# A change to a kernel

A Trainium2 kernel in raw Bass. Each change is traced through the code before it is run; then its result is given, and at the end why.

## The inputs

From the reference program:

~~~python
D_MODEL = 1024
BATCH = 1
SEQ = 512
DEPTH = 2
DEC_BATCH = 1
DEC_SEQ = 64
PAST_LEN = 128
CHUNK = 64
N_META = 16
N_AB = (DEPTH + 1) // 2
N_POOL = DEPTH // 2
A_HEADS = 4
A_DK = 128
A_DV = 128
A_KW = A_HEADS * A_DK
A_VW = A_HEADS * A_DV
B_HEADS = 4
B_DH = 128
B_QW = B_HEADS * B_DH
IDX_HEADS = 4
IDX_DIM = 64
TOPK_MAX = 256
Q_BLOCK = 128
MIX_W = A_VW + B_QW
IN_SPLITS = (A_KW, A_KW, A_VW, A_VW, B_QW, B_DH, B_DH, IDX_HEADS * IDX_DIM, IDX_DIM, IDX_HEADS)
IN_COLS = sum(IN_SPLITS)
ROPE_THETA = 500000.0
ROT_FRAC = 4
POOL_WINDOWS = (2, 4, 8, 16)
POOL_GROUP = D_MODEL // len(POOL_WINDOWS)
POOL_HIST = max(POOL_WINDOWS) - 1
D_FF = 2816
RMS_EPS = 1e-6
NEG_BIG = -1e30
kernel_name = 'hybrid_streaming_hgrn2_dsa_pool_step'
_drawn_inputs = setup_inputs
def setup_inputs(seed: int = 0) -> dict:
    key = jax.random.key(seed)
    ks = jax.random.split(key, 25)
    f32 = jnp.float32
    def nrm(k, shape, scale=1.0):
        return jax.random.normal(k, shape, f32) * scale
    def gain(k, shape):
        return 1.0 + 0.05 * jax.random.normal(k, shape, f32)
    return {
        'x_prompt': nrm(ks[0], (BATCH, SEQ, D_MODEL)),
        'x_sample': nrm(ks[1], (DEC_BATCH, DEC_SEQ, D_MODEL)),
        'cache_k': nrm(ks[2], (N_AB, DEC_BATCH, PAST_LEN, B_DH)),
        'cache_v': nrm(ks[3], (N_AB, DEC_BATCH, PAST_LEN, B_DH)),
        'cache_ki': nrm(ks[4], (N_AB, DEC_BATCH, PAST_LEN, IDX_DIM)),
        'state_hgrn': nrm(ks[5], (N_AB, DEC_BATCH, A_HEADS, A_DK, A_DV), 0.5),
        'state_pool': nrm(ks[6], (N_POOL, DEC_BATCH, POOL_HIST, D_MODEL)),
        'meta_tokens': nrm(ks[7], (N_META, D_MODEL)),
        'norm_ffn1': gain(ks[8], (DEPTH, D_MODEL)),
        'ffn1_wg': nrm(ks[9], (DEPTH, D_MODEL, D_FF), D_MODEL ** -0.5),
        'ffn1_wu': nrm(ks[10], (DEPTH, D_MODEL, D_FF), D_MODEL ** -0.5),
        'ffn1_wd': nrm(ks[11], (DEPTH, D_FF, D_MODEL), D_FF ** -0.5),
        'norm_mix': gain(ks[12], (DEPTH, D_MODEL)),
        'norm_ffn2': gain(ks[13], (DEPTH, D_MODEL)),
        'ffn2_wg': nrm(ks[14], (DEPTH, D_MODEL, D_FF), D_MODEL ** -0.5),
        'ffn2_wu': nrm(ks[15], (DEPTH, D_MODEL, D_FF), D_MODEL ** -0.5),
        'ffn2_wd': nrm(ks[16], (DEPTH, D_FF, D_MODEL), D_FF ** -0.5),
        'ab_w_in': nrm(ks[17], (N_AB, D_MODEL, IN_COLS), D_MODEL ** -0.5),
        'ab_w_out': nrm(ks[18], (N_AB, MIX_W, D_MODEL), MIX_W ** -0.5),
        'hgrn_lb_logits': nrm(ks[19], (N_AB, A_KW), 0.5),
        'hgrn_out_norm': gain(ks[20], (N_AB, A_VW)),
        'attn_q_norm': gain(ks[21], (N_AB, B_DH)),
        'attn_k_norm': gain(ks[22], (N_AB, B_DH)),
        'pool_w': nrm(ks[23], (N_POOL, len(POOL_WINDOWS), POOL_GROUP, POOL_GROUP), POOL_GROUP ** -0.5),
        'pool_scale': gain(ks[24], (N_POOL, D_MODEL)),
    }
def setup_inputs(seed=0):
    import zlib
    import numpy as np
    out = dict(_drawn_inputs(seed))
    spreads = {}
    factors = {'state_hgrn': 6.342,
     'hgrn_out_norm': 3.187,
     'attn_q_norm': 8.0,
     'norm_ffn2': 3.29,
     'pool_scale': 4.641}
    for name, (base, spread) in spreads.items():
        noise = np.random.default_rng([zlib.crc32(name.encode()), seed]).standard_normal(out[name].shape)
        drawn = base * np.exp(spread * noise) if base else spread * noise
        out[name] = __import__('jax').numpy.asarray(drawn.astype(out[name].dtype))
    for name, factor in factors.items():
        out[name] = (out[name] * factor).astype(out[name].dtype)
    return out
~~~

## The kernel

This version passes the check below. Parts that the changes do not touch are left out, as marked.

~~~python
from contextlib import ExitStack
import numpy as np
import concourse.bass as bass
from concourse import mybir
F32 = mybir.dt.float32
F16 = mybir.dt.float16
BF16 = mybir.dt.bfloat16
U32 = mybir.dt.uint32
AXIS_X = mybir.AxisListType.X
ACT = mybir.ActivationFunctionType
ALU = mybir.AluOpType
P = 128
# ... lines 13 to 17 left out
NT = N_PROMPT + N_SAMPLE
HALF = NT // 2
SMP0, TAIL0 = MAIN, MAIN + N_SAMPLE
DC = D_MODEL // P
FC = D_FF // P
HEADS, DH = 4, 128
IDX_HEADS, IDX_DIM = 4, 64
# ... lines 25 to 33 left out
FFN_UNITS = FC + DC
# ... lines 35 to 37 left out
QW = DC // 2 * P
STEP_W, MIX_W = 4 * QW, 7 * QW
WSLOT = 8 * QW
# ... lines 41 to 51 stand in the diff
VW = DH + IDX_HEADS
TILES = 5
ROWS = [P, P, P, P, N_SAMPLE + TAIL]
# ... lines 55 to 61 left out
LOAD0 = {0: 0, 1: FFN_UNITS, 2: FFN_UNITS + IN_UNITS}
LOAD0[3] = LOAD0[2] + FFN_UNITS
LOAD0[5] = LOAD0[3] + FFN_UNITS
# ... lines 65 to 67 left out
def build(nc, d):
    with ExitStack() as ctx:
        def sb(name, shape, dt=F32):
            return ctx.enter_context(nc.sbuf_tensor(name, shape, dt))
        def sem(name):
            return ctx.enter_context(nc.semaphore(name))
        resid = sb("resid", [P, DC, NT])
        BIG = 42240
# ... lines 76 to 87 left out
        wmax, _, wexp, wdown, wscale, wback = (scales[:, 72 + 2 * i:74 + 2 * i] for i in range(6))
# ... lines 89 to 101 left out
        ones = sb("ones", [P, P])
# ... lines 103 to 106 left out
        ARENA = BIG - PREP0
        arena = big[:, PREP0:BIG]
        W16_0 = ARENA - 2 * MIX_W
        w16 = arena[:, W16_0:ARENA].bitcast(F16).rearrange("p (b a n) -> p b a n", b=2, a=2)
        HN = (FC + 2) * NT
        hid_half = arena[:, 0:HN].rearrange("p (s n) -> p s n", n=HALF)
        hid = arena[:, 0:HN].rearrange("p (s n) -> p s n", n=NT)
# ... lines 114 to 121 stand in the diff
            top[0] += n
            assert top[0] <= ARENA, top[0]
            return arena[:, top[0] - n:top[0]]
# ... lines 125 to 130 left out
        w_out = arena[:, 0:OUT_UNITS * DC * P].rearrange("p (u n) -> p u n", u=OUT_UNITS)
# ... lines 132 to 141 left out
        probs = [x.rearrange("p (h n) -> p h n", h=HEADS)
                 for x in (eg[:, 0:HEADS * 528], arena[:, past_w_out:past_w_out + HEADS * 528])]
# ... lines 144 to 181 left out
        assert top[0] <= W16_0
# ... lines 183 to 186 left out
        ps = ctx.enter_context(nc.psum_tensor("ps", [P, 8, 512], F32))
        psf = ps[:, :, :].rearrange("p b n -> p (b n)")
        rnorm_all = psf[:, 6 * 512:6 * 512 + NT]
        junk = [work.bitcast(F16)[:, 0:DN_W], xop.rearrange("p a q c n -> p (a q c n)")[:, 0:DN_W]]
        hall = [ps[:, 7, 304 + part:305 + part] for part in range(2)]
        gall = ps[:, 7, 8:14]
        def wall(stage, u, b, step):
            if isinstance(u, int) and u < 2:
                bank = {0: 4 + b, 2: 3, 3: 7 - 4 * b, 5: 7 - 4 * b}[stage]
            elif step or isinstance(u, int) and u == FC:
                bank = 7 - b
            else:
                bank = 7 - 4 * b
            return ps[:, bank, 300 + b:301 + b]
        def top_half(ap):
# ... lines 202 to 210 left out
        wall_done = sem("wall_done")
        wexp_done, wdown_done = sem("wexp_done"), sem("wdown_done")
        wscale_done = sem("wscale_done")
        wback_done = sem("wback_done")
# ... lines 215 to 222 left out
        rows_done, mix_done, whigh1_done = sem("rows_done"), sem("mix_done"), sem("whigh1_done")
        wlow1_done = sem("wlow1_done")
        prod_done = [sem("prod_done%d" % b) for b in range(2)]
# ... lines 226 to 234 stand in the diff
        resid_done = sem("resid_done")
        square_done = sem("square_done")
        sumsq_zero = sem("sumsq_zero")
# ... lines 238 to 256 left out
        def _(sync):
# ... lines 258 to 268 left out
            def load_first(f):
                for b in range(2):
                    sync.wait_ge(wlow_done, f * FFN_UNITS + b + 1)
                    load(d["w_up"][f], b, b, STEP_W)
            def load_ffn(f, first=True):
                if first:
                    load_first(f)
                with sync.Fori(1, PAIRS) as i:
                    for b in range(2):
                        sync.wait_ge(wlow1_done, 2 * i + b - 1 + f * FC)
                        sync.wait_ge(mix_done, 2 * i + b - 1 + f * FC)
                        load(d["w_up"][f], 2 * i + b, b, STEP_W)
                with sync.Fori(0, DC // 2) as i:
                    for b in range(2):
                        sync.wait_ge(wlow_done, 2 * i + f * FFN_UNITS + FC + b + 1)
                        load(d["w_dn"][f], 2 * i + b, b, FC * P)
            load_ffn(0)
            for b in range(2):
                sync.wait_ge(wlow_done, FFN_UNITS + b + 1)
# ... lines 288 to 297 left out
            with sync.Fori(0, DC) as i:
                sync.wait_ge(resid_done, i + 2 + 5 * DC + 1)
                sync.dma_start(d["y"][:, bass.ds(i, 1), :], resid[:, bass.ds(i, 1), :]).then_inc(s["y_out"], 16)
            sync.wait_ge(s["y_out"], 16 * DC)
        @block.gpsimd
        def _(pool):
# ... lines 304 to 314 left out
            def mix_weights(stage, u, b):
                f = FFN_OF_STAGE[stage]
                if u < 2:
                    pool.wait_ge(rows_done, f * FFN_UNITS + u + 1)
                else:
                    pool.wait_ge(weights_in[b], 16 * ((u + LOAD0[stage]) // 2 + 1))
                    pool.wait_ge(wlow_done, f * FFN_UNITS + u + 1)
# ... lines 322 to 374 left out
            g.tensor_tensor(zf, gate_a, gate_b, ALU.add).then_inc(s["gate_logf"], 1)
# ... lines 376 to 417 left out
            for gi in POOL_SHARE:
                cs, step, k = slice(2 * gi, 2 * gi + 2), 1, 0
                src = ue[:, cs]
                while step < POOL_WINDOWS[gi]:
                    dst = (sums, sums2)[k % 2][:, cs]
                    lo = 2 * step - 1
# ... lines 424 to 434 left out
        def _(act):
# ... lines 436 to 459 left out
            def bound(stage, u, b, width=STEP_W, past_up=False):
                n = u + LOAD0[stage]
                f = FFN_OF_STAGE[stage]
                act.wait_ge(weights_in[b], 16 * ((n - b) // 2 + 1) if isinstance(n, int) else n * 8 + 16 - 8 * b)
                if isinstance(u, int) and u < 2:
                    out = wslot[:, b, STEP_W:WSLOT]
                else:
                    act.wait_ge(rows_done, u + f * FFN_UNITS)
                    out = junk[past_up][:, 0:width]
                a.activation(out, wslot[:, b, 0:width], ACT.Square, accum_out=wmax[:, b:b + 1]).then_inc(rows_done, 1)
            def step_high1(stage, u, b, slot_busy=True):
                f = FFN_OF_STAGE[stage]
                act.wait_ge(wscale_done, u + f * FFN_UNITS + 1)
                if not isinstance(u, int) or u >= 2:
                    act.wait_ge(prod_done[b], (u - b) // 2 * 7 + 7 * PAIRS * f if isinstance(u, int)
                                else (u - b) * 7 // 2 + 7 * PAIRS * f)
                elif slot_busy:
                    act.wait_ge(unit_done, DONE0[stage] - 2 + u + 2 + 1)
                a.activation(w16[:, b, 0, 0:3 * QW], wslot[:, b, QW:STEP_W], ACT.Copy, scale=wscale[:, b:b + 1]) \
                    .then_inc(whigh1_done, 1)
            def step_high2(stage, u, b):
                act.wait_ge(mix_done, u + FFN_OF_STAGE[stage] * FC + 1)
                a.activation(w16[:, b, 0, 3 * QW:MIX_W], wslot[:, b, STEP_W:WSLOT], ACT.Copy,
                             scale=wscale[:, b:b + 1]).then_inc(whigh_done, 1)
            def down_high(stage, u, b):
                f = FFN_OF_STAGE[stage]
                act.wait_ge(wscale_done, u + f * FFN_UNITS + 1)
                if isinstance(u, int) and u < FC + 2:
                    act.wait_ge(prod_done[b], 7 * PAIRS * (f + 1))
                else:
# ... lines 490 to 514 stand in the diff
                a.activation(hid16[:, c, 0], hid[:, c + 2], ACT.Copy, scale=hscale[:, part:part + 1]) \
                    .then_inc(hhigh_done, 1)
            X_FROM = [xf[:, 0:4, 0:HALF], xf[:, 4:8, 0:HALF], tf[:, 0], xf[:, 4:8, HALF:NT], tf[:, 1], tf[:, 2], tf[:, 3]]
            X_READY = [(x_scaled, 16, 0), (x_scaled, 16, 4), (x_mixed, 6, 0), (x_scaled, 16, 12), (x_mixed, 6, 2),
                       (x_mixed, 6, 4), (x_mixed4, 2, 0)]
            def x_highs(f, q):
                ready, each, first = X_READY[q]
                for k in range(2):
                    n = 2 * k + 2 if ready is x_scaled else k + 1
                    act.wait_ge(ready, each * f + first + n)
                    a.activation(xop[:, 0, q, 2 * k:2 * k + 2], X_FROM[q][:, 2 * k:2 * k + 2], ACT.Copy).then_inc(x_high, 1)
            def turn(stage, i, head=()):
# ... lines 527 to 549 stand in the diff
            def first_turn(stage):
                f = FFN_OF_STAGE[stage]
                x_highs(f, 0)
                if stage == 0:
                    step_high1(stage, 1, 1, False)
                x_highs(f, 1)
# ... lines 556 to 572 stand in the diff
                f = FFN_OF_STAGE[stage]
                first_turn(stage)
                with act.Fori(1, HEAD_PAIRS) as i:
                    turn(stage, i)
                turn(stage, HEAD_PAIRS)
                for i in range(HEAD_PAIRS + 1, PAIRS):
                    at = 3 * (i - HEAD_PAIRS - 1)
                    turn(stage, i, range(at, at + 3))
# ... lines 581 to 585 left out
                with act.Fori(0, DC // 2 - 2) as i:
# ... lines 587 to 591 left out
                down_high(stage, FFN_UNITS - 2, 0)
                bound(stage, FFN_UNITS - 1, 1, DN_W, True)
# ... lines 594 to 634 left out
            for n, dst in enumerate((kit, qit[:, 0], qit[:, 1])):
                act.wait_ge(unit_done, U + n + 1)
                a.activation(split(dst), halves(2 * (n % 2)), ACT.Copy).then_inc(s["raw_evac"], 1)
            for t in range(TILES):
                act.wait_ge(s["ai_mm"], t + 1)
                a.activation(va[0:ROWS[t], t], ps[0:ROWS[t], 4 + t % 2, :], ACT.Copy).then_inc(s["ai_evac"], 1)
            n = 0
            for t in range(TILES):
                for h in range(IDX_HEADS):
# ... lines 644 to 646 left out
                    bank = 4 + 2 * (n % 2)
                    a.activation(relu_sc[0:ROWS[t], n % 2, 0:WIDTH[t]],
                                 psf[0:ROWS[t], bank * 512:bank * 512 + WIDTH[t]], ACT.Relu,
                                 scale=IDX_DIM ** -0.5).then_inc(s["relu_done"], 1)
                    n += 1
            act.wait_ge(unit_done, U + 3 + 1)
            a.activation(split(kt), halves(2), ACT.Copy).then_inc(s["raw_evac"], 1)
# ... lines 654 to 661 left out
            for h in range(HEADS):
                act.wait_ge(unit_done, U + 8 + h + 1)
                a.activation(split(zf[:, h]), halves(2 * (h % 2)), ACT.Copy).then_inc(s["raw_evac"], 1)
# ... lines 665 to 668 left out
            a.activation(gate_a, gate_a, ACT.Ln, bias=ones[:, 0:1]).then_inc(s["gate_l1"], 1)
# ... lines 670 to 673 left out
            a.activation(rqs[:, 0:4], ps[:, 4, 0:16].rearrange("p (t h) -> p t h", t=4), ACT.Sqrt, bias=eps[:, 0:1],
                         scale=1.0 / DH)
            a.activation(rqs[0:ROWS[4], 4], ps[0:ROWS[4], 4, 16:20], ACT.Sqrt, bias=eps[0:ROWS[4], 0:1],
                         scale=1.0 / DH).then_inc(s["qroot_done"], 1)
# ... lines 678 to 714 left out
            for t in range(TILES):
# ... lines 716 to 718 left out
                a.activation(kd_tok[0:ROWS[t], t], ps[0:ROWS[t], 6 + t % 2, :], ACT.Copy).then_inc(s["kdt_evac"], 1)
# ... lines 720 to 735 left out
            a.activation(o_root[0:ROWS[4], 16:20], ps[0:ROWS[4], 0, 16:20], ACT.Sqrt, bias=eps[0:ROWS[4], 0:1],
                         scale=1.0 / DH).then_inc(s["oroot_done"], 1)
# ... lines 738 to 779 left out
        def _(dve):
# ... lines 781 to 813 left out
            def x_operands(stage):
# ... lines 815 to 823 left out
                def mix(t, k):
                    lo, hi = slice(2 * k, 2 * k + 2), slice(4 + 2 * k, 6 + 2 * k)
# ... lines 826 to 830 left out
                    v.tensor_tensor(tf[:, t, lo], left, right, ALU.subtract).then_inc(x_mixed, 1)
# ... lines 832 to 862 left out
            def add_one(base, c, b):
                dve.wait_ge(square_done, c + base + 1)
                dve.wait_ge(sumsq_done, c + base)
                v.tensor_tensor(square_sum[:, 0:NT], square_sum[:, 0:NT], square[:, b, :], ALU.add).then_inc(sumsq_done, 1)
            def add_squares(base, i, b):
                add_one(base, i + b, b)
            def update_chunk(stage, unit, c, b, factor):
                dve.wait_ge(unit_done, unit + 2 + 1)
                r = split(resid[:, bass.ds(c, 1), :].rearrange("p a n -> p (a n)"))
                v.scalar_tensor_tensor(r, halves(4 * b), factor, r, ALU.mult, ALU.add).then_inc(resid_done, 1)
# ... lines 873 to 879 left out
            def weight_scale(stage, u, b, step=True):
                n = u + FFN_OF_STAGE[stage] * FFN_UNITS + 1
                dve.wait_ge(wall_done, n + 1 if stage == 2 and isinstance(u, int) and u == 0 else n)
                v.tensor_scalar(wexp[:, b:b + 1].bitcast(U32), wall(stage, u, b, step).bitcast(U32), 1, EXPONENT,
                                ALU.logical_shift_right, ALU.bitwise_and).then_inc(wexp_done, 1)
                dve.wait_ge(wexp_done, n)
                v.tensor_scalar(wdown[:, b:b + 1], wexp[:, b:b + 1], 2.0 ** 51, TINY_ROOT, ALU.mult, ALU.max) \
                    .then_inc(wdown_done, 1)
                dve.wait_ge(wdown_done, n)
                v.reciprocal(wscale[:, b:b + 1], wdown[:, b:b + 1]).then_inc(wscale_done, 1)
            def weight_back(stage, u, b, inv=None):
# ... lines 891 to 893 left out
                v.tensor_scalar(wback[:, b:b + 1], wdown[:, b:b + 1], inv, None, ALU.mult).then_inc(wback_done, 1)
            def step_low1(stage, u, b):
                dve.wait_ge(whigh1_done, u + FFN_OF_STAGE[stage] * FC + 1)
                v.scalar_tensor_tensor(w16[:, b, 1, 0:3 * QW], wslot[:, b, QW:STEP_W], wscale[:, b:b + 1],
                                       w16[:, b, 0, 0:3 * QW], ALU.mult, ALU.subtract).then_inc(wlow1_done, 1)
            def step_low2(stage, u, b):
                dve.wait_ge(whigh_done, u + FFN_OF_STAGE[stage] * FFN_UNITS + 1)
                v.scalar_tensor_tensor(w16[:, b, 1, 3 * QW:MIX_W], wslot[:, b, STEP_W:WSLOT], wscale[:, b:b + 1],
                                       w16[:, b, 0, 3 * QW:MIX_W], ALU.mult, ALU.subtract).then_inc(wlow_done, 1)
            def down_low(stage, u, b):
                dve.wait_ge(whigh_done, u + FFN_OF_STAGE[stage] * FFN_UNITS + 1)
                v.scalar_tensor_tensor(w16[:, b, 1, 0:DN_W], wslot[:, b, 0:DN_W], wscale[:, b:b + 1],
                                       w16[:, b, 0, 0:DN_W], ALU.mult, ALU.subtract).then_inc(wlow_done, 1)
            def first_units(stage):
                for b in range(2):
                    weight_scale(stage, b, b)
# ... lines 910 to 935 stand in the diff
                dve.wait_ge(wback_done, 2 * i + f * FFN_UNITS + 2)
# ... lines 937 to 948 stand in the diff
            def ffn(stage, next_stage=None, last=False):
                f = FFN_OF_STAGE[stage]
                ix = inv_x[:, stage:stage + 1]
                def hidden_part(part):
                    pairs = slice(0, HEAD_PAIRS) if part == 0 else slice(HEAD_PAIRS, PAIRS)
# ... lines 954 to 964 left out
                def hidden_low(c, part):
                    dve.wait_ge(hhigh_done, c + FC * f + 1)
                    v.scalar_tensor_tensor(hid16[:, c, 1], hid[:, c + 2], hscale[:, part:part + 1], hid16[:, c, 0],
# ... lines 968 to 1033 stand in the diff
                weight_scale(stage, FC + 1, 1, step=False)
                hidden_scale(1)
                for c in range(HEAD, FC):
# ... lines 1037 to 1041 left out
                def down_update(u, c, b):
                    dve.wait_ge(wback_done, u + f * FFN_UNITS + 1)
                    dve.wait_ge(part_mm, c + DC * f + 1)
                    r = split(resid[:, bass.ds(c, 1), :].rearrange("p a n -> p (a n)"))
                    v.scalar_tensor_tensor(r, halves(4 * b), wback[:, b:b + 1], r, ALU.mult, ALU.add) \
# ... lines 1047 to 1049 left out
                    v.scalar_tensor_tensor(r, halves(4 * b + 2), wback_last[:, b:b + 1], r, ALU.mult, ALU.add) \
                        .then_inc(resid_done, 1)
                def down_turn(u, c, b, split_next=True, add=True):
# ... lines 1053 to 1081 left out
            v.memset(ones[:], 1.0).then_inc(ones_set, 1)
# ... lines 1083 to 1090 left out
            for c in range(DC):
# ... lines 1092 to 1094 left out
                v.tensor_tensor(square_sum[:, 0:NT], square_sum[:, 0:NT], square[:, c % 2, :], ALU.add).then_inc(sumsq_done, 1)
# ... lines 1096 to 1118 left out
            v.tensor_tensor(lb_shift, lb, lb_e, ALU.add).then_inc(s["lb_done"], 1)
            def rope(x, table, bank):
                link(v.tensor_tensor(x, x, ropes[:, 0], ALU.mult))
                link(v.tensor_tensor(split(act_out[:, 0, :]), halves(bank), split(ropes[:, 1]), ALU.mult))
                v.tensor_tensor(x, x, act_out[:, 0, :], ALU.add).then_inc(s["rope_done"], 1)
# ... lines 1124 to 1252 left out
            for h in range(HEADS + 1):
                if h < HEADS:
                    if h >= 2:
                        dve.wait_ge(s["ospread_mm"], h - 1)
                    v.tensor_tensor(o_diag[h % 2].rearrange("p (t n) -> p t n", t=TILES),
                                    ident[:].rearrange("p (a n) -> p a n", a=1).to_broadcast([P, TILES, P]),
                                    o_rnorm[:, h:20:HEADS].rearrange("p (t a) -> p t a", a=1)
                                    .to_broadcast([P, TILES, P]), ALU.mult).then_inc(s["odiag_done"], 1)
                if h:
                    g = act_out[:, (h - 1) % 2, :]
                    dve.wait_ge(s["ospread_mm"], h)
                    at = (4 + 2 * ((h - 1) % 2)) * 512
# ... lines 1265 to 1268 left out
            for t in range(TILES + 1):
# ... lines 1270 to 1279 left out
                for h in range(HEADS):
# ... lines 1281 to 1283 left out
                    bank = 2 * (h % 2)
# ... lines 1285 to 1297 left out
            def to_ue(c):
# ... lines 1299 to 1301 left out
                for lo, n, dst in ((0, MAIN, PP0), (TAIL0, TAIL, PP0 + MAIN), (SMP0, N_SAMPLE, PS0)):
                    v.scalar_tensor_tensor(ue[:, c, dst:dst + n], resid[:, c, lo:lo + n], gains[:, 4, c:c + 1],
                                           rnorm_all[:, lo:lo + n], ALU.mult, ALU.mult).then_inc(s["ue_done"], 1)
# ... lines 1305 to 1309 left out
            def window_sums(gi):
                cs, step, k = slice(2 * gi, 2 * gi + 2), 1, 0
                src = ue[:, cs]
                while step < POOL_WINDOWS[gi]:
                    dst = bufs[k % 2][:, cs]
                    lo = 2 * step - 1
# ... lines 1316 to 1348 left out
        def _(pe):
            mm = nc.tensor.matmul
# ... lines 1351 to 1359 left out
            def row_total(out, rows, signal):
                mm(out, ones16[:], top_half(rows), start=True, stop=True, skip_group_check=True).then_inc(signal, 1)
            def unit_total(stage, u, b, step=True):
                pe.wait_ge(rows_done, u + FFN_OF_STAGE[stage] * FFN_UNITS + 1)
# ... lines 1364 to 1381 left out
            def product16(bank, w_high, w_low, x_high, x_low, k, n):
                product_part(bank, w_high, x_high, k == 0, False)
                product_part(bank, w_high, x_low, False, False)
                return product_part(bank, w_low, x_high, False, k == n - 1)
            def product_step(b, name, signal, first=False, x_waits=None):
                q, x, at = PRODUCTS[name]
                w = w16[:, b, :, q * QW:(q + 1) * QW].rearrange("p a (c n) -> p a c n", c=DC // 2)
                out = ps[:, 3 * b + at, 0:HALF]
                for c in range(DC // 2):
                    start = c == 0 and name in BEGINS
                    if x_waits and c % 2 == 0:
                        pe.wait_ge(x_high, x_waits[0] + c // 2)
                    mm(out, w[:, 0, c], xop[:, 0, x, c], start=start, stop=False, skip_group_check=True)
                    mm(out, w[:, 1, c], xop[:, 0, x, c], start=False, stop=False, skip_group_check=True)
                    if x_waits and c % 2 == 0:
                        pe.wait_ge(x_waits[1], x_waits[2] + c // 2)
                    last = mm(out, w[:, 0, c], xop[:, 1, x, c], start=False,
                              stop=(c == DC // 2 - 1), skip_group_check=True)
                last.then_inc(signal, 1)
            def ffn(stage, next_stage=None, last_stage=False):
                f = FFN_OF_STAGE[stage]
                n0 = f * FFN_UNITS
                def ready(i, b, name):
# ... lines 1405 to 1421 stand in the diff
                    low, at = (x_low, 12 * f + 2 * x + 1) if x < 6 else (x_low4, 2 * f + 1)
                    product_step(b, name, prod_done[b], x_waits=(14 * f + 2 * x + 1, low, at))
# ... lines 1424 to 1430 stand in the diff
                                if hidden is not None and b == 1:
                                    pe.wait_ge(wexp_done, 2 * i + 2 + n0 + 1)
                                    hidden_total(f, hidden)
                            ready(i, b, name)
                            product_step(b, name, prod_done[b])
                for b, name in ((0, "P1"), (1, "P1"), (0, "P2"), (1, "P2"), (0, "P5"), (1, "P5"), (0, "P3"), (0, "P6"),
                                (1, "P3"), (0, "P7"), (1, "P6"), (0, "P4"), (1, "P7"), (1, "P4")):
                    if name == "P6" and b == 0:
# ... lines 1439 to 1441 left out
                with pe.Fori(1, HEAD_PAIRS) as i:
                    pair(i)
                pair(HEAD_PAIRS, hidden=0)
                pe.wait_ge(hscale_done, 2 * f + 1)
                with pe.Fori(HEAD_PAIRS + 1, PAIRS - 1) as i:
                    pair(i)
                pair(PAIRS - 1, last=True)
                def down(i, b, follow=False, last=False):
                    u = 2 * i + b + FC
                    pe.wait_ge(wlow_done, u + n0 + 2 + 1)
                    pe.wait_ge(resid_done, 2 * i + b + DC * stage + 1)
# ... lines 1453 to 1459 stand in the diff
                                hidden_total(f, 1)
                            pe.wait_ge(hlow_done, FC * f + c + 1)
                        if c == 3 and not last:
                            unit_total(stage, u + 1, 1 - b, step=False)
                        if c == 3 and last and next_stage:
                            unit_total(next_stage, 0, 0)
                        if c == HEAD and (next_stage or not last):
                            pe.wait_ge(wexp_done, u + n0 + 2)
# ... lines 1468 to 1470 left out
                        bank, k, n = (4 * b, c, HEAD) if c < HEAD else (4 * b + 2, c - HEAD, FC - HEAD)
                        last_mm = product16(bank, w[:, 0, c, :], w[:, 1, c, :], hid16[:, c, 0], hid16[:, c, 1], k, n)
# ... lines 1473 to 1475 left out
                for b in range(2):
                    down(0, b, follow=(b == 0))
                with pe.Fori(1, DC // 2 - 1) as i:
                    for b in range(2):
                        down(i, b)
                for b in range(2):
                    down(DC // 2 - 1, b, last=(b == 1))
                if not last_stage:
# ... lines 1484 to 1489 stand in the diff
            sum_squares(0)
            unit_total(0, 0, 0)
            spread(0)
# ... lines 1493 to 1508 left out
            def exchange(table, src, bank, signal):
                last = product(bank, perms[:, table, :], src, 0, 1)
# ... lines 1511 to 1544 left out
            for t in range(TILES):
                for h in range(IDX_HEADS):
                    if n >= 2:
                        pe.wait_ge(s["relu_done"], n - 1)
                    bank = 4 + 2 * (n % 2)
# ... lines 1550 to 1563 left out
            for n in range(4, 8):
# ... lines 1565 to 1569 left out
                if n == 4:
                    product(6, ones[:], square[:, 0, :], 0, 1).then_inc(s["ksum_mm"], 1)
# ... lines 1572 to 1590 left out
            for n, (kind, hp, h) in enumerate(LEVEL_PASSES):
# ... lines 1592 to 1597 left out
                for t in range(TILES):
# ... lines 1599 to 1604 left out
                    for a in range(2):
# ... lines 1606 to 1609 left out
                        at = (t % 2) * 256 + a * P if t < 4 else a * P
# ... lines 1611 to 1659 left out
            for h in range(HEADS):
# ... lines 1661 to 1665 left out
                at = (4 + 2 * (h % 2)) * 512
# ... lines 1667 to 1669 left out
            def logits(t, heads):
                r = ROWS[t]
                for h in heads:
# ... lines 1673 to 1677 left out
                    bank = 2 * (h % 2)
# ... lines 1679 to 1782 left out
        last = mm(ps[0:ROWS[t], 4, 4 * t + h:4 * t + h + 1], square[:, (h + 1) % 2, t * P:t * P + ROWS[t]],
                  ones[:, 0:1], start=True, stop=True)
# ... lines 1785 to 1803 left out
    return table.astype(np.float32), np.eye(P, dtype=np.float32)[perm]
# ... lines 1805 to 1822 left out
def steps(wg, wu):
    pairs = [units(w).reshape(PAIRS, 2, P, 2, QW) for w in (wg, wu)]
    order = [np.stack([u[:, 1, :, 0], u[:, 0, :, 0], u[:, 0, :, 1], u[:, 1, :, 1]], 2) for u in pairs]
# ... lines 1826 to 1886 left out
~~~

## The check

Each version is built for the chip and then run in the instruction-level simulator with its race detector on. The run must end, and the outputs must be finite and agree with the reference within bounds. A version can fail by a data race, a semaphore race, a deadlock, NaN or inf, wrong values, a read of memory that it has not written, or a refusal by the build. The simulator fills memory that was never written with NaN and refuses most reads of bytes that still belong to an earlier tile.

## Change 1, to the kernel above

~~~diff
--- before.py
+++ after.py
@@ -41,11 +41,11 @@
 PAIRS = FC // 2
 HEAD = 12
 HEAD_PAIRS = HEAD // 2
-FAST = "P1", "P6", "P5", "P2", "P7", "P3", "P4"
+FAST = "P1", "P5", "P6", "P2", "P7", "P3", "P4"
 FIRST = "P1", "P2", "P5", "P3", "P6", "P7", "P4"
 PRODUCTS = {"P1": (0, 0, 0), "P2": (1, 1, 0), "P5": (3, 2, 2), "P3": (6, 3, 2),
             "P6": (4, 4, 1), "P7": (5, 5, 1), "P4": (2, 6, 1)}
-BEGINS = "P1", "P5", "P6"
+BEGINS = "P1", "P5"
 EXPONENT = 0x7F800000
 TINY = 2.0 ** -100
 TINY_ROOT = 2.0 ** -70
@@ -114,8 +114,9 @@
         hid16 = arena[:, 0:HN].bitcast(F16).rearrange("p (s a n) -> p s a n", a=2, n=NT)
         xf = arena[:, HN - DC * NT:HN].rearrange("p (c n) -> p c n", c=DC)
         tf = arena[:, HN - 2 * DC * NT:HN - DC * NT].rearrange("p (q c n) -> p q c n", q=4, c=DC // 2)
-        tmp = arena[:, HN:HN + 8 * HALF].rearrange("p (b q n) -> p b q n", b=2, q=4)
-        assert HN + 8 * HALF <= W16_0
+        hid_pair = arena[:, 0:HN].rearrange("p (s h n) -> p s h n", h=2, n=HALF)
+        tmp = arena[:, HN:HN + 4 * HALF].rearrange("p (b q n) -> p b q n", b=2, q=2)
+        assert HN + 4 * HALF <= W16_0
         act4 = act_out[:, :, :].rearrange("p b (h n) -> p (b h) n", h=2)
         top = [0]
         def take(n):
@@ -226,9 +227,10 @@
         p1_done = [sem("p1_done%d" % b) for b in range(2)]
         p5_done = [sem("p5_done%d" % b) for b in range(2)]
         u2_done = [sem("u2_done%d" % b) for b in range(2)]
-        u3_done = [sem("u3_done%d" % b) for b in range(2)]
-        c_done = [sem("c_done%d" % b) for b in range(2)]
+        c12_done = [sem("c12_done%d" % b) for b in range(2)]
+        c22_done = [sem("c22_done%d" % b) for b in range(2)]
         silu1_done, hid1_done = sem("silu1_done"), sem("hid1_done")
+        silu2_done, hid2_done = sem("silu2_done"), sem("hid2_done")
         ones_set = sem("ones_set")
         hid_done = sem("hid_done")
         silu_done = sem("silu_done")
@@ -490,25 +492,43 @@
                     act.wait_ge(unit_done, u - FC + DONE0[stage] + 1)
                 a.activation(w16[:, b, 0, 0:DN_W], wslot[:, b, 0:DN_W], ACT.Copy, scale=wscale[:, b:b + 1]) \
                     .then_inc(whigh_done, 1)
-            def keep_p1(f, i, b, order):
-                act.wait_ge(prod_done[b], 7 * i + 7 * PAIRS * f + order.index("P1") + 1)
-                if b == 1 and not (f == 0 and isinstance(i, int) and i == 0):
-                    act.wait_ge(hid_done, i + PAIRS * f)
-                a.activation(tmp[:, b, 1], ps[:, 3 * b, 0:HALF], ACT.Copy).then_inc(p1_done[b], 1)
+            def later(f, i):
+                return not (f == 0 and isinstance(i, int) and i == 0)
+            def product_of(f, i, b, order, name):
+                act.wait_ge(prod_done[b], 7 * i + 7 * PAIRS * f + order.index(name) + 1)
+            def seed_p1(f, i, b, order):
+                product_of(f, i, b, order, "P1")
+                if later(f, i):
+                    act.wait_ge(hid2_done if b else silu2_done, i + PAIRS * f)
+                a.activation(ps[:, 3 * b + 1, 0:HALF], ps[:, 3 * b, 0:HALF], ACT.Copy).then_inc(p1_done[b], 1)
             def keep_p5(f, i, b, order):
-                act.wait_ge(prod_done[b], 7 * i + 7 * PAIRS * f + order.index("P5") + 1)
-                a.activation(tmp[:, b, 3], ps[:, 3 * b + 2, 0:HALF], ACT.Copy).then_inc(p5_done[b], 1)
+                product_of(f, i, b, order, "P5")
+                if later(f, i):
+                    act.wait_ge(hid_done if b else silu_done, i + PAIRS * f)
+                a.activation(tmp[:, b, 1], ps[:, 3 * b + 2, 0:HALF], ACT.Copy).then_inc(p5_done[b], 1)
+            def keep_u2(f, i, b, order):
+                product_of(f, i, b, order, "P6")
+                if later(f, i):
+                    act.wait_ge(hid_done if b else silu_done, i + PAIRS * f)
+                a.activation(tmp[:, b, 0], ps[:, 3 * b + 1, 0:HALF], ACT.Copy).then_inc(u2_done[b], 1)
             def silu_first(f, i, order):
                 act.wait_ge(wback_done, 2 * i + f * FFN_UNITS + 1)
-                act.wait_ge(prod_done[0], 7 * i + 7 * PAIRS * f + order.index("P2") + 1)
-                if not (f == 0 and isinstance(i, int) and i == 0):
+                product_of(f, i, 0, order, "P2")
+                if later(f, i):
                     act.wait_ge(hid1_done, i + PAIRS * f)
                 a.activation(act4[:, 0], ps[:, 0, 0:HALF], ACT.Silu, scale=wback[:, 0:1]).then_inc(silu1_done, 1)
+            def silu_second(f, i, order):
+                act.wait_ge(wback_done, 2 * i + f * FFN_UNITS + 1)
+                product_of(f, i, 0, order, "P4")
+                if later(f, i):
+                    act.wait_ge(hid2_done, i + PAIRS * f)
+                a.activation(act4[:, 2], ps[:, 1, 0:HALF], ACT.Silu, scale=wback[:, 0:1]).then_inc(silu2_done, 1)
             def silu_rest(f, i):
-                act.wait_ge(c_done[0], i + PAIRS * f + 1)
-                if not (f == 0 and isinstance(i, int) and i == 0):
+                act.wait_ge(c22_done[0], i + PAIRS * f + 1)
+                act.wait_ge(c12_done[0], i + PAIRS * f + 1)
+                if later(f, i):
                     act.wait_ge(hid_done, i + PAIRS * f)
-                a.activation(act4[:, 1:4], tmp[:, 0, 0:3], ACT.Silu, scale=wback[:, 0:1]).then_inc(silu_done, 1)
+                a.activation(act4[:, 1:4:2], tmp[:, 0, 0:2], ACT.Silu, scale=wback[:, 0:1]).then_inc(silu_done, 1)
             def hidden_high(f, c, part):
                 if c >= 2:
                     act.wait_ge(hlow_done, FC * f + c - 1)
@@ -527,23 +547,26 @@
                 f = FFN_OF_STAGE[stage]
                 last_turn = isinstance(i, int) and i == PAIRS - 1
                 step_high1(stage, 2 * i + 1, 1)
-                keep_p1(f, i, 0, FAST)
+                seed_p1(f, i, 0, FAST)
                 step_high2(stage, 2 * i + 1, 1)
                 keep_p5(f, i, 0, FAST)
+                keep_u2(f, i, 0, FAST)
                 bound(stage, 2 * i + 2, 0, DN_W if last_turn else STEP_W)
                 silu_first(f, i, FAST)
                 for c in head[:1]:
                     act.wait_ge(hscale_done, 2 * f + 1)
                     hidden_high(f, c, 0)
+                if not last_turn:
+                    step_high1(stage, 2 * i + 2, 0)
+                seed_p1(f, i, 1, FAST)
                 if last_turn:
                     down_high(stage, FC, 0)
                 else:
-                    step_high1(stage, 2 * i + 2, 0)
-                keep_p1(f, i, 1, FAST)
-                silu_rest(f, i)
-                if not last_turn:
                     step_high2(stage, 2 * i + 2, 0)
                 keep_p5(f, i, 1, FAST)
+                keep_u2(f, i, 1, FAST)
+                silu_second(f, i, FAST)
+                silu_rest(f, i)
                 bound(stage, 2 * i + 3, 1, DN_W if last_turn else STEP_W)
                 for c in head[1:]:
                     hidden_high(f, c, 0)
@@ -556,17 +579,21 @@
                 if stage == 0:
                     step_high2(stage, 1, 1)
                 for b in range(2):
-                    keep_p1(f, 0, b, FIRST)
+                    seed_p1(f, 0, b, FIRST)
                 x_highs(f, 2)
                 x_highs(f, 3)
                 bound(stage, 2, 0)
                 silu_first(f, 0, FIRST)
                 for b in range(2):
                     keep_p5(f, 0, b, FIRST)
-                for q in range(4, 7):
-                    x_highs(f, q)
+                x_highs(f, 4)
+                x_highs(f, 5)
+                keep_u2(f, 0, 0, FIRST)
+                x_highs(f, 6)
+                keep_u2(f, 0, 1, FIRST)
                 bound(stage, 3, 1)
                 step_high1(stage, 2, 0)
+                silu_second(f, 0, FIRST)
                 silu_rest(f, 0)
                 step_high2(stage, 2, 0)
             def ffn(stage, next_stage=None, last=False):
@@ -910,26 +937,14 @@
                     weight_back(stage, b, b, inv_x[:, stage:stage + 1])
                     step_low1(stage, b, b)
                     step_low2(stage, b, b)
-            def sum_u2(f, i, b, order):
-                dve.wait_ge(prod_done[b], 7 * i + 7 * PAIRS * f + order.index("P6") + 1)
-                dve.wait_ge(p1_done[b], i + PAIRS * f + 1)
-                if b == 0 and not (f == 0 and isinstance(i, int) and i == 0):
-                    dve.wait_ge(silu_done, i + PAIRS * f)
-                v.tensor_tensor(tmp[:, b, 0], ps[:, 3 * b + 1, 0:HALF], tmp[:, b, 1], ALU.add).then_inc(u2_done[b], 1)
-            def sum_u3(f, i, b, order):
+            def sum_c22(f, i, b, order):
                 dve.wait_ge(prod_done[b], 7 * i + 7 * PAIRS * f + order.index("P7") + 1)
-                v.tensor_tensor(tmp[:, b, 2], ps[:, 3 * b + 1, 0:HALF], tmp[:, b, 1], ALU.add).then_inc(u3_done[b], 1)
-            def sum_c22(f, i, b):
                 dve.wait_ge(p5_done[b], i + PAIRS * f + 1)
-                dve.wait_ge(u3_done[b], i + PAIRS * f + 1)
-                v.tensor_tensor(tmp[:, b, 2], tmp[:, b, 2], tmp[:, b, 3], ALU.add)
+                v.tensor_tensor(tmp[:, b, 1], ps[:, 3 * b + 1, 0:HALF], tmp[:, b, 1], ALU.add).then_inc(c22_done[b], 1)
             def sum_c12(f, i, b, order):
                 dve.wait_ge(prod_done[b], 7 * i + 7 * PAIRS * f + order.index("P3") + 1)
                 dve.wait_ge(u2_done[b], i + PAIRS * f + 1)
-                v.tensor_tensor(tmp[:, b, 0], ps[:, 3 * b + 2, 0:HALF], tmp[:, b, 0], ALU.add)
-            def sum_c21(f, i, b):
-                dve.wait_ge(prod_done[b], 7 * i + 7 * PAIRS * f + 7)
-                v.tensor_tensor(tmp[:, b, 1], ps[:, 3 * b + 1, 0:HALF], tmp[:, b, 1], ALU.add).then_inc(c_done[b], 1)
+                v.tensor_tensor(tmp[:, b, 0], ps[:, 3 * b + 2, 0:HALF], tmp[:, b, 0], ALU.add).then_inc(c12_done[b], 1)
             def hidden_first(f, i, order):
                 dve.wait_ge(silu1_done, i + PAIRS * f + 1)
                 dve.wait_ge(prod_done[1], 7 * i + 7 * PAIRS * f + order.index("P2") + 1)
@@ -937,12 +952,22 @@
                 h = hid_half[:, bass.ds(4 * i + 4, 1), :].rearrange("p a n -> p (a n)")
                 v.scalar_tensor_tensor(h, ps[:, 3, 0:HALF], wback[:, 1:2], act4[:, 0], ALU.mult, ALU.mult) \
                     .then_inc(hid1_done, 1)
+            def hidden_second(f, i):
+                dve.wait_ge(silu2_done, i + PAIRS * f + 1)
+                dve.wait_ge(prod_done[1], 7 * i + 7 * PAIRS * f + 7)
+                dve.wait_ge(wback_done, 2 * i + f * FFN_UNITS + 2)
+                h = hid_half[:, bass.ds(4 * i + 6, 1), :].rearrange("p a n -> p (a n)")
+                v.scalar_tensor_tensor(h, ps[:, 4, 0:HALF], wback[:, 1:2], act4[:, 2], ALU.mult, ALU.mult) \
+                    .then_inc(hid2_done, 1)
             def hidden_rest(f, i):
                 dve.wait_ge(silu_done, i + PAIRS * f + 1)
-                dve.wait_ge(c_done[1], i + PAIRS * f + 1)
-                v.scalar_tensor_tensor(hid_half[:, bass.ds(4 * i + 5, 3), :], tmp[:, 1, 0:3], wback[:, 1:2], act4[:, 1:4],
+                dve.wait_ge(c22_done[1], i + PAIRS * f + 1)
+                dve.wait_ge(c12_done[1], i + PAIRS * f + 1)
+                v.scalar_tensor_tensor(hid_pair[:, bass.ds(2 * i + 2, 2), 1, :], tmp[:, 1, 0:2], wback[:, 1:2], act4[:, 1:4:2],
                                        ALU.mult, ALU.mult).then_inc(hid_done, 1)
             def hidden_pair_max(f, i):
+                dve.wait_ge(hid1_done, i + PAIRS * f + 1)
+                dve.wait_ge(hid2_done, i + PAIRS * f + 1)
                 dve.wait_ge(hid_done, i + PAIRS * f + 1)
                 v.tensor_reduce(hmax[:, bass.ds(i, 1)], hid_half[:, bass.ds(4 * i + 4, 4), :].rearrange("p a n -> p (a n)"),
                                 AXIS_X, ALU.max, apply_absolute_value=True).then_inc(hpart_done, 1)
@@ -968,66 +993,61 @@
                                            ALU.mult, ALU.subtract).then_inc(hlow_done, 1)
                 def turn(i, head=(), after_max=None):
                     last_turn = isinstance(i, int) and i == PAIRS - 1
-                    sum_c21(f, i - 1, 1)
+                    hidden_second(f, i - 1)
+                    sum_c12(f, i - 1, 1, FAST if not isinstance(i, int) or i > 1 else FIRST)
                     hidden_rest(f, i - 1)
+                    dve.wait_ge(hid1_done, i + PAIRS * f)
+                    dve.wait_ge(hid2_done, i + PAIRS * f)
                     dve.wait_ge(hid_done, i + PAIRS * f)
                     weight_back(stage, 2 * i + 1, 1, ix)
                     step_low1(stage, 2 * i + 1, 1)
-                    sum_u2(f, i, 0, FAST)
+                    step_low2(stage, 2 * i + 1, 1)
+                    sum_c22(f, i, 0, FAST)
                     hidden_pair_max(f, i - 1)
                     if after_max:
                         after_max()
-                    step_low2(stage, 2 * i + 1, 1)
-                    sum_u3(f, i, 0, FAST)
-                    sum_c22(f, i, 0)
+                    if not last_turn:
+                        weight_scale(stage, 2 * i + 2, 0)
+                    sum_c12(f, i, 0, FAST)
                     for c in head[:1]:
                         hidden_low(c, 0)
-                    sum_c12(f, i, 0, FAST)
-                    if not last_turn:
-                        weight_scale(stage, 2 * i + 2, 0)
-                    sum_c21(f, i, 0)
                     if last_turn:
                         weight_scale(stage, FC, 0)
-                        sum_u2(f, i, 1, FAST)
                         down_low(stage, FC, 0)
                     else:
                         step_low1(stage, 2 * i + 2, 0)
-                        sum_u2(f, i, 1, FAST)
                         step_low2(stage, 2 * i + 2, 0)
-                        dve.wait_ge(silu_done, i + PAIRS * f + 1)
+                    sum_c22(f, i, 1, FAST)
+                    hidden_first(f, i, FAST)
+                    if not last_turn:
+                        for done in (silu1_done, silu2_done, silu_done):
+                            dve.wait_ge(done, i + PAIRS * f + 1)
                         weight_back(stage, 2 * i + 2, 0, ix)
-                    hidden_first(f, i, FAST)
-                    sum_u3(f, i, 1, FAST)
-                    sum_c22(f, i, 1)
                     for c in head[1:]:
                         hidden_low(c, 0)
-                    sum_c12(f, i, 1, FAST)
                     if not last_turn:
                         weight_scale(stage, 2 * i + 3, 1)
                 weight_scale(stage, 2, 0)
-                sum_u2(f, 0, 0, FIRST)
-                sum_u3(f, 0, 0, FIRST)
-                sum_c22(f, 0, 0)
                 sum_c12(f, 0, 0, FIRST)
-                sum_c21(f, 0, 0)
-                sum_u2(f, 0, 1, FIRST)
+                sum_c22(f, 0, 0, FIRST)
+                hidden_first(f, 0, FIRST)
+                sum_c22(f, 0, 1, FIRST)
                 step_low1(stage, 2, 0)
-                sum_u3(f, 0, 1, FIRST)
-                sum_c22(f, 0, 1)
-                sum_c12(f, 0, 1, FIRST)
                 step_low2(stage, 2, 0)
-                dve.wait_ge(silu_done, PAIRS * f + 1)
+                for done in (silu1_done, silu2_done, silu_done):
+                    dve.wait_ge(done, PAIRS * f + 1)
                 weight_back(stage, 2, 0, ix)
-                hidden_first(f, 0, FIRST)
                 weight_scale(stage, 3, 1)
-                with dve.Fori(1, HEAD_PAIRS) as i:
+                turn(1)
+                with dve.Fori(2, HEAD_PAIRS) as i:
                     turn(i)
                 turn(HEAD_PAIRS, after_max=lambda: hidden_part(0))
                 hidden_scale(0)
                 for i in range(HEAD_PAIRS + 1, PAIRS):
                     at = 3 * (i - HEAD_PAIRS - 1)
                     turn(i, range(at, at + 3))
-                sum_c21(f, PAIRS - 1, 1)
+                hidden_second(f, PAIRS - 1)
+                sum_c12(f, PAIRS - 1, 1, FAST)
                 hidden_rest(f, PAIRS - 1)
                 hidden_pair_max(f, PAIRS - 1)
                 hidden_part(1)
@@ -1405,17 +1425,19 @@
                     at = i + PAIRS * f
                     if name == "P1":
                         pe.wait_ge(wlow_done, 2 * i + b + n0 + 2 + 1)
-                    first_pair = isinstance(i, int)
-                    if name in BEGINS and not first_pair:
-                        pe.wait_ge((silu1_done if b == 0 else hid1_done) if name == "P1" else c_done[b], at)
-                    if name == "P2":
+                    first_pair = isinstance(i, int) and i == 0
+                    if name == "P1" and not first_pair:
+                        pe.wait_ge(hid1_done if b else silu1_done, at)
+                    if name == "P5" and not first_pair:
+                        pe.wait_ge(c12_done[b], at)
+                    if name in ("P2", "P6"):
                         pe.wait_ge(p1_done[b], at + 1)
                     if name == "P3":
                         pe.wait_ge(p5_done[b], at + 1)
                     if name == "P7":
                         pe.wait_ge(u2_done[b], at + 1)
                     if name == "P4":
-                        pe.wait_ge(u3_done[b], at + 1)
+                        pe.wait_ge(c22_done[b], at + 1)
                 def first_step(b, name):
                     ready(0, b, name)
                     x = PRODUCTS[name][1]
@@ -1424,7 +1446,7 @@
                 def pair(i, hidden=None, last=False):
                     for b in range(2):
                         for name in FAST:
-                            if last and b == 1 and name == "P6":
+                            if last and b == 1 and name == "P5":
                                 unit_total(stage, FC, 0)
                             if name == "P4" and not last:
                                 unit_total(stage, 2 * i + 2 + b, b)
@@ -1453,7 +1475,7 @@
                     w = w16[:, b, :, 0:DN_W].rearrange("p a (c n) -> p a c n", c=FC)
                     if follow:
                         pe.wait_ge(silu1_done, PAIRS * (f + 1))
-                        pe.wait_ge(c_done[0], PAIRS * (f + 1))
+                        pe.wait_ge(silu2_done, PAIRS * (f + 1))
                     for c in range(FC):
                         if follow:
                             if c == 5:
@@ -1484,6 +1506,10 @@
                     sum_squares(stage + 1)
             pe.wait_ge(ones_set, 4)
             pe.wait_ge(ident_in, 16)
+            for bank in (1, 4):
+                for lo in range(0, HALF, P):
+                    n = min(P, HALF - lo)
+                    mm(ps[:, bank, lo:lo + n], ones[:], ones[:, 0:n], start=True, stop=True)
             mm(ps[:, 7, 0:2], ones[:], ones[:, 0:2], start=True, stop=True).then_inc(unit_done, 2)
             pe.wait_ge(gmax_done, 1)
             mm(gall, ones[:], gmax, start=True, stop=True).then_inc(gall_done, 1)
~~~

### Trace

1. The hunks in order.
- Constants: `FAST` becomes P1, P5, P6, P2, P7, P3, P4. `BEGINS` loses P6.
- Buffers: `tmp` shrinks to 2 slots per b; `hid_pair` is a new view of `hid`.
- Semaphores: `u3_done` and `c_done` go; `c12_done`, `c22_done`, `silu2_done` and `hid2_done` arrive.
- ACT: `seed_p1` copies bank 3b into bank 3b+1; `keep_u2` and `silu_second` are new; `silu_rest` takes two slots.
- ACT `turn` and `first_turn` are reordered.
- DVE: `sum_u2`, `sum_u3` and `sum_c21` go; `hidden_second` is new; `turn` and the first pair are reordered, with `turn(1)` peeled.
- PE: `ready` gets new waits, the `unit_total(stage, FC, 0)` hook moves to P5, and `down` waits for `silu2_done`.
- PE start-up: matmuls of ones into banks 1 and 4.

2. Names and sizes. The prompt is 512 + 16 = 528 columns and the sample 64, so NT = 592 and HALF = 296. `ROWS` and the `HEADS * 528` slices agree. `tmp` halves, so space closes. `hid_pair[:, 2i+2 : 2i+4, 1]` is half rows 4i+5 and 4i+7; `hidden_first` writes 4i+4 and `hidden_second` 4i+6. The four rows read by `hidden_pair_max` are all written, and it waits on all three semaphores.

3. Operand legality. `seed_p1` is an ACT copy from PSUM to PSUM in fp32, a 4-byte write. `sum_c22`, `sum_c12` and `hidden_second` each have one PSUM input. `act4[:, 1:4:2]` picks 1 and 3, two slots, as does `tmp[:, 0, 0:2]`. These close.

4. Can a turn deadlock? Take i = 2, f = 0.
- PE P1 (b=0) waits `silu1_done` 2 and unit 4's low parts, all from the previous turn. P5 waits `c12_done[0]` 2, from the previous turn. P6 waits `p1_done[0]` 3.
- ACT `seed_p1` needs `prod_done[0]` 15 and `silu2_done` 2, its own earlier work. `step_high2(5)`, `keep_p5` (16) and `keep_u2` (17) follow; P7 needs that `u2_done`.
- DVE `sum_c22` needs P7 (19) and `p5_done`; P4 needs `c22_done[0]`.
- ACT `step_high1(6, 0)` needs `prod_done[0]` 21 and `wscale_done` 7. DVE scales unit 6 after `sum_c22`, from the `unit_total` before P4, whose `rows_done` comes from the earlier `bound`.
- For b=1, P6 waits `seed_p1(1)`, which needs `hid2_done` 2; `hidden_second(1)` is first in the DVE turn.
- DVE waits for all three silus before `weight_back`. ACT reaches them from P4 (b=0), `c22_done[0]` and `c12_done[0]`, all earlier. No cycle.

5. First pair, order FIRST. DVE's `sum_c12(0,0)` needs P3 and `u2_done[0]`; ACT reaches `keep_u2` after `x_highs` 4 and 5. P6 uses operand 4 and P7 operand 5, both copied by then. P4 (b=0) needs operand 6, copied next, and `c22_done[0]`. `turn(1)` passes FIRST to the pending `sum_c12(0, 1)`, so the P3 index is 3 there and 5 afterwards. This closes.

6. Last turn, i = 10. `unit_total(stage, FC, 0)` at P5 (b=1) waits the `bound` of unit 22, which ACT issues after `keep_u2` (b=0). `down_high` waits `prod_done[0]` 77 and comes after `seed_p1(1)`, so P6 (b=1) is not held. After the loop `hidden_second`, `sum_c12` and `hidden_rest` run for pair 10. `down(0, 0)` into banks 0 and 1 waits `silu1_done` and `silu2_done`, the last readers of those banks. Closes.

7. Races on banks and slots. Bank 0: P2 waits `p1_done`, P1 waits `silu1_done`. Bank 3: P1 waits `hid1_done`. Bank 2/5: P5 waits `c12_done[b]`, P3 waits `p5_done`. Bank 1/4: the seed waits the reader of the previous P4, P6 waits the seed, P7 waits `u2_done`, P4 waits `c22_done`. `tmp` slots are rewritten only after `silu_done` (b=0) or `hid_done` (b=1). `act4[:, 2]` is rewritten after `hid2_done`. No unordered pair appears.

8. What does P6 do with the seed? `product_step` computes `start = c == 0 and name in BEGINS`, so P6 now starts with `start=False`. It must add to data that ACT wrote. The Trainium skill's PSUM page says ACT writes leave the written bits alone, and that a matmul without the start flag adds where the bit is set and overwrites where it is clear. So columns 0..295 of banks 1 and 4 need set bits when P6 of pair 0 begins.

9. For stages after the first, `down` of the previous FFN or the output projection writes banks such as `halves(0)` and `halves(4)` over all HALF columns, which sets the bits; whether a left-out line clears them later is not visible. Within an FFN, the pair before leaves them set, and `wall` for u >= 2 uses banks 7 and 6 in steps. The open question is pair 0 of stage 0.

10. That pair relies on the new loop:
`mm(ps[:, bank, lo:lo + n], ones[:], ones[:, 0:n], start=True, stop=True)` for lo = 0, 128, 256 with n = 128, 128, 40. Per the same PSUM page, a start matmul clears the bits of the whole 2 KiB bank over the quadrants written, then sets its own columns. After lo = 0, columns 0..127 are set. After lo = 128, only 128..255. After lo = 256, only 256..295. So in bank 1 the bits of columns 0..255 end up clear.

11. Bank 4 loses more. After the loop come `sum_squares(0)` and `unit_total(0, 0, 0)`. For stage 0, u = 0, `wall` gives bank `4 + b` = 4, column 300, and `row_total` uses `start=True`. It writes all 128 partitions, so every bit of bank 4 in 0..295 is cleared. The previous kernel did not mind, since P6 started its own group there. Could a left-out matmul set the bits again before pair 0? `sum_squares` and `spread` have bodies not printed; `rnorm_all` puts the spread result in banks 6 and 7. Nothing printed writes bank 1 or 4 across 0..255.

12. Consequence, stage 0, pair 0. The first matmul of P6 overwrites the P1 seed in columns 0..255 of bank 1 and in all of bank 4. `keep_u2` then reads P6 instead of P1 + P6. P7 and P4 build on it, so `tmp[:, b, 0]`, `tmp[:, b, 1]` and bank 3b+1 all lack P1. Three of the four half blocks of hidden chunks 0 and 1, gate and up, are wrong by a whole product term. Everything remains finite, and the error passes through `resid` to the outputs. Memory was written by the seed, so no unwritten read arises.

13. Ranking. Waits, slots and banks close. The one fault found is the accumulation onto cleared bits at the first pair, certain on every schedule if the bits are followed bank-wide as stated. It would pass only if a start cleared no more than its own columns. The forecast is finite wrong values.

Verdict before the run: it gives wrong values (chance of passing: 30 in 100).

### Result

The version failed with a data race.

~~~text
PsumBankConflict: PSUM bank conflict (core 0): PE WRITE(ps) and the earlier DVE READ(ps) both use PSUM bank 3, partitions 0-31, and nothing orders them: the earlier instruction is DVE instruction #291 and engine PE is only synchronized with DVE instructions through #290.
Prior Instruction I-4483 : DVE TensorScalarPtr wait:S[wback_done]>=22 out=[dt.float32@big_set+29504:[[42240, 128], [1, 296]]] in=[dt.float32@ps_set+1536:[[4096, 128], [1, 296]], dt.float32@scales_set+83:[[160, 128], [1, 1]], dt.float32@act_out_set:[[1184, 128], [1, 296]]] op0=AluOpType.mult reverse0=False op1=AluOpType.mult reverse1=False apply_transpose=False is_tensor_scalar_addr=False is_scalar_tensor_tensor=True is_tensor_tensor_scan=False negate_second_output=False  update:S[hid1_done]++1
Current Instruction I-9298 :  PE Matmult wait:S[rows_done]>=24 out=[dt.float32@ps_set+1837:[[4096, 128], [1, 1]]] in=[dt.bfloat16@scales_set+147:[[320, 128], [1, 1]], dt.bfloat16@ones16_set:[[128, 128], [1, 128]]] start_tensor_calc=True stop_tensor_calc=True tile_size=(128, 128) tile_position=(0, 0)  update:S[wall_done]++1
~~~

## Trying a fix

The PE write at 1837 is bank 3, column 301; its `rows_done` 24 makes it `unit_total(stage, FC + 1, 1, step=False)`, at c == 3 of `down(0, 0)`. The DVE read is `hidden_first` of pair 10: row 44 of `hid_half`, bank 3, `wback_done` 22. Before the change `hidden_first` preceded `sum_u3(f, i, 1)`, whose signal P4 awaited. Now `sum_c22(f, i, 1)` precedes it, so P4's `c22_done[1]` wait covers DVE only through #290. Step 7 checked P1's `hid1_done` wait, not this last write. PE has to wait for `hid1_done` of the last pair before that total; the follow block does it once per FFN without moving DVE work. The values fault of steps 10 to 12 stays hidden behind this stop: one start matmul spanning HALF per bank, issued after the total, before P1, mends it.

~~~diff
--- before.py
+++ after.py
@@ -1441,4 +1441,8 @@
                 def first_step(b, name):
                     ready(0, b, name)
+                    if name == "P1":
+                        pe.wait_ge(x_high, 14 * f + 1)
+                        mm(ps[:, 3 * b + 1, 0:HALF], w16[:, b, 0, 0:P], xop[:, 0, 0, 0], start=True, stop=True,
+                           skip_group_check=True)
                     x = PRODUCTS[name][1]
                     low, at = (x_low, 12 * f + 2 * x + 1) if x < 6 else (x_low4, 2 * f + 1)
@@ -1477,4 +1481,5 @@
                         pe.wait_ge(silu1_done, PAIRS * (f + 1))
                         pe.wait_ge(silu2_done, PAIRS * (f + 1))
+                        pe.wait_ge(hid1_done, PAIRS * (f + 1))
                     for c in range(FC):
                         if follow:
~~~

The `hid1_done` wait orders the bank 3 read before the total, and `hidden_first` needs nothing from `down`, so no cycle arises. The added matmul sets all HALF columns of bank 3b+1 ahead of `prod_done` for P1, hence ahead of the seed. It uses P1's own ready operands. The remaining risk is an unprinted reader of bank 1 or 4 near a later stage's start, or another ordering lost in the reordered DVE turn. Chance of passing: 77 in 100.

The patched version passed the check.

The run confirms that both hunks together leave no race and correct values in the simulator; the patched version was not run on a chip. The `hid1_done` wait cures the race, though at the head of `down` it also holds the products for c = 0 to 2, which do not use bank 3. Waiting at `c == 3`, or `hidden_first` ahead of `sum_c22(f, i, 1, FAST)`, would also order the read first by the printed code. No run tested the matmul hunk alone; it leaves the start-up loop redundant.

## Why change 1 failed

The rule comes from the message and the Trainium skill's PSUM page: two engines may not use one bank and quadrant together, whatever the columns. The protection before the change was indirect: a signal attached to a DVE compute instruction also vouches for the DVE work issued ahead of it. On a chip an overlap can corrupt the read, but P4 and earlier `down` products run between, so an actual overlap is unproved (not run).

The trace in hindsight. Step 6 went wrong in its final "Closes." It tested the `down` products in banks 0 and 1, not the total that `down` issues at `c == 3`. Step 7 closed bank 3 with "P1 waits `hid1_done`", but no P1 follows the last pair of that FFN before the total, so its "No unordered pair appears" is false. Putting that total's arguments into `wall`, and following the removed `u3_done` wait to DVE order, would have found it. Step 13's "banks close" fell with these, and its forecast of wrong values was not the failure that the run reported.

The fault of steps 8 to 11 follows from the PSUM page's bank-wide clearing, but the first run stopped at the race, so its effect is not run. It also rests on the left-out bodies of `sum_squares` and `spread` not setting those bits again. The patched version avoids it: in `first_step`, after the stage 0 total in bank 4, one start matmul per bank sets columns 0..295 ahead of the seed. Step 12's "all lack P1" overstated it: by its own first sentence, bank 1 keeps the seed in columns 256..295.

To carry over. When a change replaces a semaphore wait or reorders the instruction that increments it, list the earlier instructions of that engine which the old wait also covered. Check that something still orders each of them before the waiting engine's later accesses, reads included, to the same PSUM bank and quadrant, and before its later accesses to the same SBUF bytes where either side writes. Small totals at a loop's exit count too.
